# Reshaping the sync-queue DMAs that load query weights and expert rows in 32-row blocks

A Trainium2 kernel in raw Bass, reviewed for correctness before it was run.

## The reference

~~~python
import math
import jax
import jax.numpy as jnp
from jax import lax
import numpy as np
D_MODEL = 1024
BATCH = 1
SEQ = 512
DEPTH = 2
LRU_WIDTH = D_MODEL
LRU_BLOCKS = 8
LRU_BLOCK = LRU_WIDTH // LRU_BLOCKS
CONV_WIDTH = 4
LRU_C = 8.0
FOX_HEADS = 16
FOX_HEAD_DIM = D_MODEL // FOX_HEADS
FOX_WIDTH = FOX_HEADS * FOX_HEAD_DIM
FOX_BLOCK = 128
MLSTM_HEADS = 8
MLSTM_HEAD_DIM = D_MODEL // MLSTM_HEADS
MLSTM_WIDTH = MLSTM_HEADS * MLSTM_HEAD_DIM
MLSTM_CHUNK = 64
N_BRANCHES = 3
PEER_HEADS = 8
PEER_TOPK = 16
N_KEYS = 128
N_EXPERTS = N_KEYS * N_KEYS
PEER_QDIM = 256
PEER_HALF = PEER_QDIM // 2
PEER_BLOCK = 64
NORM_EPS = 1e-6
IN_SIZES = (LRU_WIDTH, 3 * FOX_WIDTH, FOX_HEADS, 3 * MLSTM_WIDTH, 2 * MLSTM_HEADS, MLSTM_WIDTH, N_BRANCHES * D_MODEL)
IN_COLS = LRU_WIDTH + 3 * FOX_WIDTH + FOX_HEADS + 3 * MLSTM_WIDTH + 2 * MLSTM_HEADS + MLSTM_WIDTH + N_BRANCHES * D_MODEL
kernel_name = 'hybrid_rglru_fox_mlstm_peer'
def rms_norm(x, w):
    xf = x.astype(jnp.float32)
    y = xf * lax.rsqrt(jnp.mean(xf * xf, axis=-1, keepdims=True) + NORM_EPS)
    return (y * w.astype(jnp.float32)).astype(x.dtype)
def head_layer_norm(h, w):
    mu = jnp.mean(h, axis=-1, keepdims=True)
    hc = h - mu
    var = jnp.mean(hc * hc, axis=-1, keepdims=True)
    return hc * lax.rsqrt(var + NORM_EPS) * w.astype(jnp.float32)
def split_columns(proj):
    cuts = []
    acc = 0
    for s in IN_SIZES[:-1]:
        acc += s
        cuts.append(acc)
    return jnp.split(proj, cuts, axis=-1)
def causal_depthwise_conv(x, w, b):
    S = x.shape[1]
    xp = jnp.pad(x, ((0, 0), (CONV_WIDTH - 1, 0), (0, 0)))
    y = xp[:, 0:S] * w[0] + b
    for k in range(1, CONV_WIDTH):
        y = y + xp[:, k:k + S] * w[k]
    return y
def rg_lru(x, wa, ba, wx, bx, lam):
    B, S, W = x.shape
    xb = x.reshape(B, S, LRU_BLOCKS, LRU_BLOCK)
    r = jax.nn.sigmoid(jnp.einsum('bsgi,gij->bsgj', xb, wa).reshape(B, S, W) + ba)
    i = jax.nn.sigmoid(jnp.einsum('bsgi,gij->bsgj', xb, wx).reshape(B, S, W) + bx)
    log_a = (-LRU_C * r * jax.nn.softplus(-lam)).astype(jnp.float32)
    a = jnp.exp(log_a)
    u = jnp.sqrt(-jnp.expm1(2.0 * log_a)) * (i * x).astype(jnp.float32)
    def combine(left, right):
        a1, b1 = left
        a2, b2 = right
        return a1 * a2, a2 * b1 + b2
    _, h = lax.associative_scan(combine, (a, u), axis=1)
    return h.astype(x.dtype)
def forgetting_attention(q, k, v, f_logit):
    B, S, H, d = q.shape
    f32 = jnp.float32
    qh = q.astype(f32).transpose(0, 2, 1, 3) * (d ** -0.5)
    kh = k.astype(f32).transpose(0, 2, 1, 3)
    vh = v.astype(f32).transpose(0, 2, 1, 3)
    c = jnp.cumsum(jax.nn.log_sigmoid(f_logit.astype(f32)), axis=1).transpose(0, 2, 1)
    kpos = jnp.arange(S)
    def block(j):
        start = j * FOX_BLOCK
        qb = lax.dynamic_slice_in_dim(qh, start, FOX_BLOCK, axis=2)
        cb = lax.dynamic_slice_in_dim(c, start, FOX_BLOCK, axis=2)
        qpos = start + jnp.arange(FOX_BLOCK)
        s = jnp.einsum('bhqd,bhkd->bhqk', qb, kh) + cb[..., :, None] - c[:, :, None, :]
        s = jnp.where(kpos[None, :] <= qpos[:, None], s, -jnp.inf)
        return jnp.einsum('bhqk,bhkd->bhqd', jax.nn.softmax(s, axis=-1), vh)
    o = lax.map(block, jnp.arange(S // FOX_BLOCK))
    return o.transpose(1, 0, 3, 2, 4).reshape(B, S, H * d).astype(q.dtype)
def mlstm_mixer(q, k, v, ig, fg, o_pre, norm_w):
    B, S, H, d = q.shape
    L = MLSTM_CHUNK
    nc = S // L
    f32 = jnp.float32
    def chunk4(t):
        return t.astype(f32).reshape(B, nc, L, H, d).transpose(1, 0, 3, 2, 4)
    def chunk3(t):
        return t.astype(f32).reshape(B, nc, L, H).transpose(1, 0, 3, 2)
    qc = chunk4(q)
    kc = chunk4(k) * (d ** -0.5)
    vc = chunk4(v)
    igc = chunk3(ig)
    lfc = chunk3(jax.nn.log_sigmoid(fg.astype(f32)))
    tril = jnp.arange(L)[:, None] >= jnp.arange(L)[None, :]
    def step(carry, inp):
        C, n, m = carry
        qb, kb, vb, ib, lb = inp
        b = jnp.cumsum(lb, axis=-1)
        dmat = jnp.where(tril, b[..., :, None] - b[..., None, :] + ib[..., None, :], -jnp.inf)
        inter = b + m[..., None]
        m_t = jnp.maximum(inter, jnp.max(dmat, axis=-1))
        w_ts = jnp.exp(dmat - m_t[..., None]) * jnp.einsum('bhtd,bhsd->bhts', qb, kb)
        dq = jnp.exp(inter - m_t)
        num = dq[..., None] * jnp.einsum('bhtd,bhde->bhte', qb, C) + jnp.einsum('bhts,bhse->bhte', w_ts, vb)
        den = dq * jnp.einsum('bhtd,bhd->bht', qb, n) + jnp.sum(w_ts, axis=-1)
        h = num / jnp.maximum(jnp.abs(den), jnp.exp(-m_t))[..., None]
        b_last = b[..., -1]
        g = b_last[..., None] - b + ib
        m_new = jnp.maximum(b_last + m, jnp.max(g, axis=-1))
        decay = jnp.exp(b_last + m - m_new)
        kw = kb * jnp.exp(g - m_new[..., None])[..., None]
        C_new = decay[..., None, None] * C + jnp.einsum('bhsd,bhse->bhde', kw, vb)
        n_new = decay[..., None] * n + jnp.sum(kw, axis=2)
        return (C_new, n_new, m_new), h
    init = (jnp.zeros((B, H, d, d), f32), jnp.zeros((B, H, d), f32), jnp.zeros((B, H), f32))
    _, hs = lax.scan(step, init, (qc, kc, vc, igc, lfc))
    h = hs.transpose(1, 0, 3, 2, 4).reshape(B, S, H, d)
    h = head_layer_norm(h, norm_w.reshape(H, d)).reshape(B, S, H * d)
    return (h * jax.nn.sigmoid(o_pre.astype(f32))).astype(q.dtype)
def token_mixer(xn, w_in, conv_w, conv_b, wa, ba, wx, bx, lam, fox_fb, m_ib, m_fb, m_nw,
                gate_b, w_br_lru, w_br_fox, w_br_mlstm, w_out):
    B, S, _ = xn.shape
    lru_in, fox_qkv, fox_f, ml_qkv, ml_if, ml_o, gate_in = split_columns(xn @ w_in)
    ya = rg_lru(causal_depthwise_conv(lru_in, conv_w, conv_b), wa, ba, wx, bx, lam)
    fqkv = fox_qkv.reshape(B, S, 3, FOX_HEADS, FOX_HEAD_DIM)
    yb = forgetting_attention(fqkv[:, :, 0], fqkv[:, :, 1], fqkv[:, :, 2], fox_f + fox_fb)
    mqkv = ml_qkv.reshape(B, S, 3, MLSTM_HEADS, MLSTM_HEAD_DIM)
    yc = mlstm_mixer(mqkv[:, :, 0], mqkv[:, :, 1], mqkv[:, :, 2],
                     ml_if[..., :MLSTM_HEADS] + m_ib, ml_if[..., MLSTM_HEADS:] + m_fb, ml_o, m_nw)
    g = jax.nn.sigmoid(gate_in + gate_b).reshape(B, S, N_BRANCHES, D_MODEL)
    merged = g[:, :, 0] * (ya @ w_br_lru) + g[:, :, 1] * (yb @ w_br_fox) + g[:, :, 2] * (yc @ w_br_mlstm)
    return merged @ w_out
def peer_ffn(x, wq, sub1, sub2, u_tab, v_tab):
    B, S, D = x.shape
    f32 = jnp.float32
    q = (x @ wq).reshape(B, S, PEER_HEADS, PEER_QDIM).astype(f32)
    s1 = jnp.einsum('bshd,nd->bshn', q[..., :PEER_HALF], sub1.astype(f32))
    s2 = jnp.einsum('bshd,nd->bshn', q[..., PEER_HALF:], sub2.astype(f32))
    v1, i1 = lax.top_k(s1, PEER_TOPK)
    v2, i2 = lax.top_k(s2, PEER_TOPK)
    cand = (v1[..., :, None] + v2[..., None, :]).reshape(B, S, PEER_HEADS, PEER_TOPK * PEER_TOPK)
    cidx = (i1[..., :, None] * N_KEYS + i2[..., None, :]).reshape(B, S, PEER_HEADS, PEER_TOPK * PEER_TOPK)
    top_s, pos = lax.top_k(cand, PEER_TOPK)
    idx = jnp.take_along_axis(cidx, pos, axis=-1)
    wgt = jax.nn.softmax(top_s, axis=-1)
    nb = S // PEER_BLOCK
    xb = x.reshape(B, nb, PEER_BLOCK, D).swapaxes(0, 1)
    ib = idx.reshape(B, nb, PEER_BLOCK, PEER_HEADS, PEER_TOPK).swapaxes(0, 1)
    wb = wgt.reshape(B, nb, PEER_BLOCK, PEER_HEADS, PEER_TOPK).swapaxes(0, 1)
    def block(args):
        xc, ic, wc = args
        act = jax.nn.gelu(jnp.einsum('bphkd,bpd->bphk', u_tab[ic], xc).astype(f32))
        coef = (wc * act).astype(x.dtype)
        return jnp.einsum('bphk,bphkd->bpd', coef, v_tab[ic])
    out = lax.map(block, (xb, ib, wb))
    return out.swapaxes(0, 1).reshape(B, S, D)
def setup_inputs(seed: int = 0) -> dict:
    key = jax.random.key(seed)
    ks = jax.random.split(key, 26)
    f32 = jnp.float32
    def nrm(k, shape, scale):
        return jax.random.normal(k, shape, f32) * scale
    a_pow = jax.random.uniform(ks[9], (DEPTH, LRU_WIDTH), f32, 0.9, 0.999)
    a0 = a_pow ** (1.0 / LRU_C)
    return {
        'x': nrm(ks[0], (BATCH, SEQ, D_MODEL), 1.0),
        'norm1_w': 1.0 + nrm(ks[1], (DEPTH, D_MODEL), 0.05),
        'w_in': nrm(ks[2], (DEPTH, D_MODEL, IN_COLS), D_MODEL ** -0.5),
        'lru_conv_w': nrm(ks[3], (DEPTH, CONV_WIDTH, LRU_WIDTH), CONV_WIDTH ** -0.5),
        'lru_conv_b': nrm(ks[4], (DEPTH, LRU_WIDTH), 0.02),
        'lru_wa': nrm(ks[5], (DEPTH, LRU_BLOCKS, LRU_BLOCK, LRU_BLOCK), LRU_BLOCK ** -0.5),
        'lru_ba': nrm(ks[6], (DEPTH, LRU_WIDTH), 0.02),
        'lru_wx': nrm(ks[7], (DEPTH, LRU_BLOCKS, LRU_BLOCK, LRU_BLOCK), LRU_BLOCK ** -0.5),
        'lru_bx': nrm(ks[8], (DEPTH, LRU_WIDTH), 0.02),
        'lru_lambda': jnp.log(a0) - jnp.log1p(-a0),
        'fox_fgate_b': jax.random.uniform(ks[10], (DEPTH, FOX_HEADS), f32, 1.0, 5.0),
        'mlstm_igate_b': nrm(ks[11], (DEPTH, MLSTM_HEADS), 0.1),
        'mlstm_fgate_b': jnp.linspace(3.0, 6.0, MLSTM_HEADS, dtype=f32)[None, :] + nrm(ks[12], (DEPTH, MLSTM_HEADS), 0.05),
        'mlstm_norm_w': 1.0 + nrm(ks[13], (DEPTH, MLSTM_WIDTH), 0.05),
        'merge_gate_b': nrm(ks[14], (DEPTH, N_BRANCHES * D_MODEL), 0.02),
        'w_br_lru': nrm(ks[15], (DEPTH, LRU_WIDTH, D_MODEL), LRU_WIDTH ** -0.5),
        'w_br_fox': nrm(ks[16], (DEPTH, FOX_WIDTH, D_MODEL), FOX_WIDTH ** -0.5),
        'w_br_mlstm': nrm(ks[17], (DEPTH, MLSTM_WIDTH, D_MODEL), MLSTM_WIDTH ** -0.5),
        'w_out': nrm(ks[18], (DEPTH, D_MODEL, D_MODEL), D_MODEL ** -0.5),
        'norm2_w': 1.0 + nrm(ks[19], (DEPTH, D_MODEL), 0.05),
        'peer_wq': nrm(ks[20], (DEPTH, D_MODEL, PEER_HEADS * PEER_QDIM), D_MODEL ** -0.5),
        'peer_subkeys1': nrm(ks[21], (DEPTH, N_KEYS, PEER_HALF), PEER_HALF ** -0.5),
        'peer_subkeys2': nrm(ks[22], (DEPTH, N_KEYS, PEER_HALF), PEER_HALF ** -0.5),
        'peer_u': nrm(ks[23], (DEPTH, N_EXPERTS, D_MODEL), D_MODEL ** -0.5),
        'peer_v': nrm(ks[24], (DEPTH, N_EXPERTS, D_MODEL), PEER_HEADS ** -0.5),
        'final_norm_w': 1.0 + nrm(ks[25], (D_MODEL,), 0.05),
    }
def reference(x, norm1_w, w_in, lru_conv_w, lru_conv_b, lru_wa, lru_ba, lru_wx, lru_bx, lru_lambda,
              fox_fgate_b, mlstm_igate_b, mlstm_fgate_b, mlstm_norm_w, merge_gate_b,
              w_br_lru, w_br_fox, w_br_mlstm, w_out, norm2_w,
              peer_wq, peer_subkeys1, peer_subkeys2, peer_u, peer_v, final_norm_w):
    for l in range(DEPTH):
        xn = rms_norm(x, norm1_w[l])
        x = x + token_mixer(xn, w_in[l], lru_conv_w[l], lru_conv_b[l], lru_wa[l], lru_ba[l],
                            lru_wx[l], lru_bx[l], lru_lambda[l], fox_fgate_b[l], mlstm_igate_b[l],
                            mlstm_fgate_b[l], mlstm_norm_w[l], merge_gate_b[l],
                            w_br_lru[l], w_br_fox[l], w_br_mlstm[l], w_out[l])
        hn = rms_norm(x, norm2_w[l])
        x = x + peer_ffn(hn, peer_wq[l], peer_subkeys1[l], peer_subkeys2[l], peer_u[l], peer_v[l])
    return rms_norm(x, final_norm_w)
_drawn_inputs = setup_inputs
def setup_inputs(seed=0):
    import zlib
    import numpy as np
    out = dict(_drawn_inputs(seed))
    spreads = {}
    factors = {'lru_ba': 4.087, 'lru_bx': 3.281, 'mlstm_igate_b': 64.0, 'merge_gate_b': 2.767}
    for name, (base, spread) in spreads.items():
        noise = np.random.default_rng([zlib.crc32(name.encode()), seed]).standard_normal(out[name].shape)
        drawn = base * np.exp(spread * noise) if base else spread * noise
        out[name] = jnp.asarray(drawn.astype(out[name].dtype))
    for name, factor in factors.items():
        out[name] = (out[name] * factor).astype(out[name].dtype)
    return out
~~~

## The kernel before

This version passed the check below.

Parts that the change does not touch are left out, as marked.

~~~python
from contextlib import ExitStack
from itertools import chain
import concourse.bass as bass
from concourse import mybir
import numpy as np
F32 = mybir.dt.float32
F32R = mybir.dt.float32r
I32 = mybir.dt.int32
U32 = mybir.dt.uint32
ALU = mybir.AluOpType
ACT = mybir.ActivationFunctionType
AX = mybir.AxisListType
ds = bass.ds
P = 128
SEQ = 512
D = 1024
DEPTH = 2
TT = SEQ // P
KC = D // P
EPS = 1e-6
FOX_H, FOX_D = 16, 64
ML_H, ML_D = 8, 128
CONV = 4
TOPK = 16
N_KEYS = 128
PEER_H = 8
SLOTS = PEER_H * TOPK
NEG = -1e30
C_LRU, C_FOX, C_FOXF = 0, D, D + 3 * D
C_ML = C_FOXF + FOX_H
C_MLI = C_ML + 3 * D
C_MLF = C_MLI + ML_H
C_O = C_MLF + ML_H
C_GATE = C_O + D
NROW = ML_H + FOX_H
I_ROW = 32
GATES = I_ROW + ML_H
DENSE = 3
ND = DENSE * P
SP_T = TT - 1
NCHUNK = N_KEYS
LEAD = 6
WROUNDS = 8 * DENSE
WB = 32
NB = ND // WB
KEPT = 2
SPILLED = NCHUNK // 4 - KEPT
NG = 6
ROUNDS = dict(LRU=2, FZ=1, FV=2, MA=4, FQ=3, MV=2, MB=4, MO=2, MQ=4, MC=4, OUT=2, WQ=4, UE=NCHUNK // 4, VE=NCHUNK // 4)
NROUND = sum(ROUNDS.values())
ROUND0 = {p: sum(list(ROUNDS.values())[:n]) for n, p in enumerate(ROUNDS)}
NSTREAM = 4 * ROUND0["UE"]
LOADS = {p: n for p, n in ROUNDS.items() if p not in ("WQ", "UE")}
NLOAD = sum(LOADS.values())
LOAD0 = {p: sum(list(LOADS.values())[:n]) for n, p in enumerate(LOADS)}
DRAINS = dict(N1=1)
for _p, _n in ROUNDS.items():
    DRAINS |= (dict(N2=1) if _p == "WQ" else {}) | ({_p: _n} if _p != "VE" else {})
DRAINS |= dict(ACC=1)
NDRAIN = sum(DRAINS.values())
# ... lines 61 to 63 left out
ROWS = [0] * (4 * LEAD + 14) + shares(18, 18) + shares(40, 32) + shares(54, 32) + shares(16, 8) \
    + [0] * 4 + shares(SLOTS, NCHUNK - 4)
assert len(ROWS) == 2 * NCHUNK and sum(ROWS[:NCHUNK]) == SLOTS
PV_COLS = {}
# ... lines 68 to 72 left out
PV = _at
PV_KEPT = PV_COLS["wgate"][0]
# ... lines 75 to 111 left out
LAST_C = [n for n, (kind, _) in enumerate(e for e in fox_steps() if e[0] in "CVY") if kind == "C"][-1]
def fox_beside():
    return [kind in "STV" for kind, _ in fox_steps()]
FILLS = {6: ["G00", "G01"], 7: ["M00", "M01"]}
# ... lines 116 to 119 left out
FILL = {name: b for b in FILLS for name in FILLS[b]}
def build(nc, x_in, w_stream, w_lru, pvec, nrows, fnorm, u_tab, v_tab, out):
    g_spill = nc.dram_tensor("g_spill", (NCHUNK // 4, P, 4 * ND), F32).ap()
    w_spill = nc.dram_tensor("w_spill", (NB, P, NCHUNK * WB), F32).ap()
    with ExitStack() as ctx:
        def sb(name, shape, dt=F32):
            return ctx.enter_context(nc.sbuf_tensor(name, shape, dt))
        def sem(name):
            return ctx.enter_context(nc.semaphore(name))
        bank = [ctx.enter_context(nc.psum_tensor(f"bank{b}", [P, SEQ], F32)) for b in range(2)]
        pair = ctx.enter_context(nc.psum_tensor("pair", [P, 2 * SEQ], F32))
        bank += [pair[:, 0:SEQ], pair[:, SEQ:2 * SEQ]]
        bank += [ctx.enter_context(nc.psum_tensor(f"bank{b}", [P, SEQ], F32)) for b in range(4, 8)]
# ... lines 133 to 153 left out
        w_lo = [sb(f"w_lo{b}", [P, D], F32R) for b in range(2)]
        ring = [sb(f"ring{s}", [P, D]) for s in range(4)]
        pv = sb("pv", [P, PV_KEPT])
        nwb = sb("nwb", [P, D])
# ... lines 158 to 183 left out
        first_expert = sb("first_expert", [P, 1])
        iota_k = sb("iota_k", [P, N_KEYS])
        iota_ki = sb("iota_ki", [P, N_KEYS], I32)
        rows = og[0:NROW, 0:5, :]
        cum = og[0:NROW, 5, :]
# ... lines 189 to 191 left out
        G_AT, M_AT = 32, 64
# ... lines 193 to 206 left out
        R = merged[:, 4:8, :]
        TI = [og[:, 0:4, :], merged[:, 0:4, :]]
        A = og[:, 4:8, :]
        TH = qk
# ... lines 211 to 216 left out
        E = att[:, 0:4096].rearrange("p (a s n) -> p a s n", a=2, s=4)
# ... lines 218 to 229 left out
        ahead = [bflat[:, 2304 + n * D:2304 + (n + 1) * D] for n in range(2)]
        value_rows = [[ahead[0], ahead[1], ring[0][:, :], ring[1][:, :]], [ring[(s + 2) % 4][:, :] for s in range(4)]]
        raw = [ring[0], ring[1], hn[:, SP_T, :], x_last]
        HH = PEER_H // 2
        HS = SLOTS // 2
# ... lines 235 to 249 left out
        win = [a[:, 0:4 * (NB - 1) * WB].rearrange("p (b i t) -> p b i t", b=NB - 1, t=WB) for a in win_at]
        hot = [qk[:, 2 * b:2 * b + 2, :].rearrange("p z (t n) -> p z t n", n=N_KEYS) for b in range(2)]
        hot1, hot2 = ([hot[b][:, z, :, :] for b in range(2)] for z in range(2))
        pickT = bank[6][:, 0:3 * P].rearrange("p (a k) -> p a k", a=3)
# ... lines 254 to 266 left out
        def dcol(buf, at):
            return buf[:, ds(at, 1)]
        subk = pcol("sub", 0, 2 * P).rearrange("p (a n) -> p a n", a=2)
        x_loaded = sem("x_loaded")
# ... lines 271 to 284 left out
        w_loaded = [sem(f"w_loaded{q}") for q in range(4)]
        wq_ready = [sem(f"wq_ready{s}") for s in range(4)]
        u_ready = [sem(f"u_ready{s}") for s in range(4)]
        out_done = sem("out_done")
        out_ready = sem("out_ready")
# ... lines 290 to 293 left out
        work = [dict(N1=(1, 1), G=(1, int(b == 0)), LRU=(2, 2), COLS=(1, int(b == 3)),
                     FQ=(4, (8, 8, 16, 22)[b]), MQ=(4, (4, 4, 6, 6)[b]), N2=(1, 1), WQ=(4, 1),
                     UT=(DENSE, int(b == 2)), UW=(WROUNDS, 2 * int(b < 2)), ACC=(1, 1))
                for b in range(4)]
        drained += [Count(drained_sem[4 + b], {p: n for p, n in work[b].items() if p != "UT"}, 1) for b in range(4)]
        filled = {4 + b: Count(sem(f"filled{4 + b}"), {p: n for p, n in work[b].items() if p not in ("ACC", "N1", "N2")}) for b in range(4)}
        one = lambda *names: {n: (1, 1) for n in names}
        layer_done = Count(sem("layer_done"), one("L"), 1)
        each_tile = dict(N1=(1, TT), N2=(1, TT))
        square_done = Count(sem("square_done"), dict(N1=(1, 2 * TT), N2=(1, 2 * TT)))
        ms_ready = Count(sem("ms_ready"), each_tile)
        sd_ready = Count(sem("sd_ready"), each_tile)
        rstd_ready = Count(sem("rstd_ready"), each_tile)
        diag_ready = Count(sem("diag_ready"), dict(N1=(1, TT)))
        xt_filled = Count(sem("xt_filled"), dict(N1=(1, KC), N2=(1, KC)))
        out_tile = Count(sem("out_tile"), dict(OUT=(1, TT - 1)))
        value_tile = Count(sem("value_tile"), dict(VE=(1, DENSE - 1)))
        nwc_loaded = sem("nwc_loaded")
        xh_ready = Count(sem("xh_ready"), dict(N1=(1, KC), N2=(1, KC)))
        split = dict(G=(1, 1), **{p: (n, 4) for p, n in ROUNDS.items() if p != "VE"})
        vsplit = dict(VE=(ROUNDS["VE"], 4))
        hi_done = Count(sem("hi_done"), split)
        split_ready = Count(sem("split_ready"), split)
        turned = Count(sem("turned"), dict(UE=(ROUNDS["UE"], 4)))
        vhi_done = Count(sem("vhi_done"), vsplit)
        vlo_ready = [Count(sem(f"vlo_ready{b}"), dict(VE=(ROUNDS["VE"], 2))) for b in range(2)]
        y_hi_ready = Count(sem("y_hi_ready"), dict(LRU=(2, 1), FQ=(4, 2), MQ=(4, 1), MC=(4, 1)))
        y_lo_ready = Count(sem("y_lo_ready"), dict(LRU=(1, 2), FQ=(4, 1), MQ=(4, 1), MC=(4, 1)))
        hn_ready = Count(sem("hn_ready"), dict(N2=(1, TT)))
        hn1_ready = Count(sem("hn1_ready"), one("N2"))
        zexp_in = Count(sem("zexp_in"), one("P", "G"))
        zexp_out = Count(sem("zexp_out"), one("P", "G"))
        rows_ready = Count(sem("rows_ready"), dict(G=(1, 3)))
        tap_ready = Count(sem("tap_ready"), dict(LRU=(2, 4)))
        th_free = Count(sem("th_free"), dict(LRU=(1, 1)))
        xc_free = Count(sem("xc_free"), dict(LRU=(1, 1)))
        la_ready = Count(sem("la_ready"), dict(LRU=(2, 1)))
        ea_ready = Count(sem("ea_ready"), dict(LRU=(2, 2)))
        q_ready = Count(sem("q_ready"), dict(LRU=(2, 1)))
        sq_ready = Count(sem("sq_ready"), dict(LRU=(2, 1)))
        lru_done = Count(sem("lru_done"), dict(LRU=(2, 1)), 1)
        merged_ready = Count(sem("merged_ready"), dict(MB=(4, 2), MC=(4, 2)), 1)
        sel_ready = Count(sem("sel_ready"), dict(FQ=(4, 1), MQ=(4, 2)))
        srow_ready = Count(sem("srow_ready"), dict(FQ=(4, 16)))
        prob_ready = Count(sem("prob_ready"), dict(FQ=(4, 16)), 2)
        rinv_ready = Count(sem("rinv_ready"), dict(FQ=(4, 16)))
        gdm_ready = Count(sem("gdm_ready"), dict(MQ=(4, 2)))
        dec_ready = Count(sem("dec_ready"), dict(MQ=(4, 8)))
        wts_ready = Count(sem("wts_ready"), dict(MQ=(4, 8)))
        h_ready = Count(sem("h_ready"), dict(MQ=(4, 2)))
        y7_hi_ready = Count(sem("y7_hi_ready"), one("MQ"))
        y7_lo_ready = Count(sem("y7_lo_ready"), one("MQ"))
        hc_ready = Count(sem("hc_ready"), dict(MQ=(4, 2)))
        hsq_ready = Count(sem("hsq_ready"), dict(MQ=(4, 2)))
        dsq_ready = Count(sem("dsq_ready"), dict(MQ=(4, 2)))
        dev_ready = Count(sem("dev_ready"), dict(MQ=(4, 2)))
        ml_y = Count(sem("ml_y"), dict(MQ=(4, 2)), 2)
        og_done = Count(sem("og_done"), dict(MO=(2, 4)))
        best_done = Count(sem("best_done"), dict(WQ=(4, 1)), 1)
        wsm_in = Count(sem("wsm_in"), dict(T=(TT, 1)))
        wsm_out = Count(sem("wsm_out"), dict(T=(TT, 1)))
        chosen = Count(sem("chosen"), dict(T=(DENSE, 1)))
        eidx_ready = Count(sem("eidx_ready"), dict(T=(1, 2)))
        ones_ready = Count(sem("ones_ready"), dict(UW=(WROUNDS, 4)))
        hot_ready = Count(sem("hot_ready"), dict(UW=(WROUNDS, 4)))
        g_used = Count(sem("g_used"), dict(U=(1, SLOTS), V=(1, SLOTS)))
        gact_ready = Count(sem("gact_ready"), one("V"))
        cf_ready = Count(sem("cf_ready"), vsplit)
        ch_ready = Count(sem("ch_ready"), vsplit)
        cl_ready = Count(sem("cl_ready"), vsplit)
        dve_step = Count(sem("dve_step"), dict(
            P=(1, 17), GE=(1, 1), LRU=(1, 32), G=(1, 22), FQ=(4, 16), MQ=(4, 6),
            WQ=(3, 82)))
        last_key_step = Count(sem("last_key_step"), dict(REST=(1, 80)))
        choose_step = Count(sem("choose_step"), dict(T=(DENSE, 69)))
        sparse_step = Count(sem("sparse_step"), dict(S=(1, 73)))
        dve_total = dve_step.total
        def stand(eng):
            eng.sem_inc(waits_taken, 1)
        def rnd(L, phase, i):
            return L * NROUND + i + ROUND0[phase]
        def loaded(L, phase, i):
            return 16 * (L * NLOAD + i + LOAD0[phase]) + 16
        def sums(count, L, name):
            return count[FILL[name]].at(L, "MQ", 0, FILLS[FILL[name]].index(name) + 1)
        def sums_of(count, L, what, p, i):
            first = int(what in "GM")
            name = f"{what}{first}{p}"
            return count[FILL[name]].at(L, "MQ", 0, 6 * i + (FILLS[FILL[name]].index(name) + 1 - 6 * first))
        TILES = dict(N1=(SP_T, 0, 1, 2), N2=(0, 1, 2, 3))
        TURN_BANK = dict(N1=[4, 5, 6, 7, 0, 1, 2, 3], N2=list(range(8)))
        def drnd(L, phase, i):
            return L * NDRAIN + i + DRAIN0[phase]
        def slots_done(L, phase, i, n):
            return 4 * rnd(L, phase, i) + (n + 4)
        def turned_rows(buf, t):
            return buf[:, t, :].rearrange("p (c q b) -> p q c b", q=4, b=32)
        def rows_by_block(t):
            return x[:, t, :].rearrange("p (q c b) -> p q c b", q=4, b=32)
        block = ctx.enter_context(nc.Block())
        @block.sync
        def _(sp):
            sp.dma_start(x[:, :, :], x_in.rearrange("(t p) d -> p t d", p=P)).then_inc(x_loaded, 16)
            def load_round(L, r, src, crossed=0):
                for s in range(4):
                    sp.wait_ge(proj_done, 4 * (L * NROUND + r) + (s + 1 if s > 1 else s + crossed + 1))
                    sp.dma_start(ring[s][:, :], src(s)).then_inc(w_ready[s], 16)
            def query_round(L, i):
                for s in range(4):
                    sp.wait_ge(proj_done, slots_done(L, "WQ", i, s - 3))
                    src = w_stream[L * NSTREAM + (4 * i + (4 * ROUND0["WQ"] + s))].rearrange("(k b) n -> b k n", b=32)
                    for q in range(4):
                        sp.dma_start(ring[s][32 * q:32 * q + 32, :].rearrange("b (k n) -> b k n", k=4),
                                     src[:, :, 256 * q:256 * q + 256]).then_inc(wq_ready[s], 16)
            def load_expert(L, i, s):
                src = u_tab[ds(L * N_KEYS * N_KEYS + 4 * P * i + s * P, P), :].rearrange("(e a) d -> a e d", a=32)
                for q in range(4):
                    sp.dma_start(raw[s][32 * q:32 * q + 32, :].rearrange("a (e d) -> a e d", e=4),
                                 src[:, :, 256 * q:256 * q + 256]).then_inc(u_ready[s], 16)
            def expert_round(L, i, store=True):
                for s in range(4):
                    sp.wait_ge(turned.sem, turned.at(L, "UE", i, s - 3))
                    load_expert(L, i, s)
                    if store:
                        store_gelu(L, i - 1, s)
            def load_value(L, i, s, later=1):
                sp.dma_start(value_rows[later][s], v_tab[ds(L * N_KEYS * N_KEYS + 4 * P * i + s * P, P), :])\
                    .then_inc(w_ready[s], 16)
            def store_gelu(L, i, s):
                sp.wait_ge(drained_sem[s], drnd(L, "UE", i) + 2)
                sp.dma_start(g_spill[ds(i, 1), :, s * ND:(s + 1) * ND].rearrange("o p n -> (o p) n"), gst[s])\
                    .then_inc(g_stored[s], 16)
            def load_gelu(L, i, z):
                sp.dma_start(gin[z], g_spill[ds(i, 1), :, :].rearrange("o p (s n) -> (o p) s n", s=4))\
                    .then_inc(g_loaded[z], 16)
            def load_weights(i, q):
                sp.dma_start(win[q].rearrange("p b i t -> p b (i t)"),
                             w_spill[0:NB - 1, :, ds(4 * WB * i, 4 * WB)].rearrange("b p n -> p b n")).then_inc(w_loaded[q], 16)
            with sp.Fori(0, DEPTH) as L:
                load_round(L, 0, lambda s: w_stream[L * NSTREAM + s], 2)
                with sp.Fori(1, ROUND0["FZ"]) as r:
                    load_round(L, r, lambda s: w_stream[L * NSTREAM + (4 * r + s)])
                load_round(L, ROUND0["FZ"], lambda s: w_stream[L * NSTREAM + (4 * (ROUND0["FQ"] - 1) + s)])
                with sp.Fori(ROUND0["FV"], ROUND0["FQ"]) as r:
                    load_round(L, r, lambda s: w_stream[L * NSTREAM + (4 * r + (s - 4))])
                with sp.Fori(ROUND0["FQ"], ROUND0["WQ"]) as r:
                    load_round(L, r, lambda s: w_stream[L * NSTREAM + (4 * r + s)])
                with sp.Fori(0, ROUNDS["WQ"]) as i:
                    query_round(L, i)
                for s in range(2):
                    sp.wait_ge(split_ready.sem, split_ready.at(L, "UE", 0, s - 3))
                    load_expert(L, 0, s)
                load_expert(L, 0, 2)
                sp.wait_ge(proj_done, slots_done(L, "UE", 0, 0))
                load_expert(L, 0, 3)
                with sp.Fori(1, LEAD + 1) as i:
                    expert_round(L, i)
                def block_out(b, z):
                    for w in range(2):
                        sp.wait_ge(drained_sem[4 + w], drained[4 + w].at(L, "UW", 4 * b, 4 * z + 4))
                        stand(sp)
                    sp.dma_start(w_spill[ds(2 * b + z, 1), :, :].rearrange("o p n -> (o p) n"), wst_at[z])\
                        .then_inc(w_stored[z], 16)
                with sp.Fori(0, NB // 2 - 1) as b:
                    for z in range(2):
                        expert_round(L, 4 * b + (LEAD + 1 + 2 * z))
                        expert_round(L, 4 * b + (LEAD + 2 + 2 * z))
                        block_out(b, z)
                b = NB // 2 - 1
                expert_round(L, 4 * b + LEAD + 1)
                expert_round(L, 4 * b + LEAD + 2)
                block_out(b, 0)
                for i in range(4 * b + LEAD + 3, SPILLED + 1):
                    expert_round(L, i)
                sp.wait_ge(chosen.sem, chosen.at(L, "T", DENSE - 1, 1))
                load_value(L, SPILLED, 0, 0)
                load_value(L, SPILLED, 1, 0)
                for i in range(SPILLED + 1, ROUNDS["UE"]):
                    expert_round(L, i, store=False)
                for z in range(2):
                    sp.wait_ge(w_stored[z], 16 * (NB // 2 - z) * (L + 1) + 16)
                load_weights(SPILLED, 0)
                for s in range(2, 4):
                    sp.wait_ge(turned.sem, turned.at(L, "UE", ROUNDS["UE"] - 1, s - 1))
                    load_value(L, SPILLED, s, 0)
                load_weights(SPILLED + 1, 1)
                for s in range(2):
                    sp.wait_ge(split_ready.sem, split_ready.at(L, "UE", ROUNDS["UE"] - 1, s + 3))
                    load_value(L, SPILLED + 1, s)
                sp.wait_ge(proj_done, slots_done(L, "UE", ROUNDS["UE"] - 1, 4))
                for i in range(2):
                    load_weights(i, KEPT + i)
                for s in range(2, 4):
                    sp.wait_ge(proj_done, slots_done(L, "VE", 1, s - 3))
                    load_value(L, SPILLED + 1, s)
                for s in range(4):
                    sp.wait_ge(g_stored[s], 16 * SPILLED * (L + 1) + 16)
                stand(sp)
                def value_round(i, y, weights=True):
                    sp.wait_ge(cf_ready.sem, cf_ready.at(L, "VE", i, -4))
                    load_gelu(L, i - KEPT, y % 2)
                    if weights:
                        load_weights(i + (2 - KEPT), y)
                    for s in range(4):
                        sp.wait_ge(proj_done, slots_done(L, "VE", i, s - 3))
                        load_value(L, i - KEPT, s)
                with sp.Fori(0, (ROUNDS["VE"] - 4) // 4) as k:
                    for y in range(4):
                        value_round(4 * k + (2 + y), y)
                for y in range(2):
                    value_round(ROUNDS["VE"] - 2 + y, y, False)
            sp.wait_ge(layer_done.sem, DEPTH + 1)
            sp.dma_start(nwb[:, :], fnorm.partition_broadcast(P)).then_inc(fnw_loaded, 16)
            for t in range(TT):
                sp.wait_ge(out_ready, t + 1)
                sp.dma_start(out[t * P:(t + 1) * P, :], hn[:, t, :]).then_inc(out_done, 16)
            sp.wait_ge(out_done, 16 * TT)
        @block.gpsimd
        def _(pool):
            nc.gpsimd.memset(ident[:, :], 0.0).then_inc(pool_step, 1)
            nc.gpsimd.memset(mask_q[:, :], 0.0).then_inc(pool_step, 1)
            nc.gpsimd.memset(mask_k[:, :], 0.0).then_inc(pool_step, 1)
            nc.gpsimd.memset(ones[:, :], 1.0).then_inc(pool_step, 1)
            nc.gpsimd.memset(inv[:, :], 1.0 / P).then_inc(pool_step, 1)
            nc.gpsimd.iota(iota_i[:, :], pattern=[[1, TOPK]], base=0, channel_multiplier=0).then_inc(pool_step, 1)
            nc.gpsimd.iota(iota_ki[:, :], pattern=[[1, N_KEYS]], base=0, channel_multiplier=0).then_inc(pool_step, 1)
            nc.gpsimd.memset(q_scale[:, :], FOX_D ** -0.5).then_inc(pool_step, 1)
            pool.wait_ge(pool_step, 8)
            nc.gpsimd.affine_select(out=ident[:, :], in_=ident[:, :], compare_op=ALU.not_equal, fill=1.0,
# ... lines 523 to 543 left out
            def expert_low(L, r, s):
                pool.wait_ge(hi_done.sem, hi_done.at(L, "UE", r, s + 1))
                nc.gpsimd.tensor_tensor(w_lo[s % 2][:, :], ring[2 + s % 2][:, :], w_hi[s % 2][:, :].bitcast(F32), ALU.subtract)\
                    .then_inc(split_ready.sem, 1)
            def value_low(L, r, s):
                pool.wait_ge(vhi_done.sem, vhi_done.at(L, "VE", r, s + 1))
                nc.gpsimd.tensor_tensor(w_lo[s % 2][:, :], value_rows[min(r, 1)][s], w_hi[s % 2][:, :].bitcast(F32), ALU.subtract)\
                    .then_inc(vlo_ready[s % 2].sem, 1)
            def split_parts(b, src, n, L, ph, i, k):
                stand(pool)
                nc.gpsimd.tensor_tensor(w_hi[b][:, 0:n], src, ones[:, 0:1].to_broadcast([P, n]), ALU.mult)\
                    .then_inc(hi_done.sem, 1)
                pool.wait_ge(hi_done.sem, hi_done.at(L, ph, i, k + 1))
                nc.gpsimd.tensor_tensor(w_lo[b][:, 0:n], src, w_hi[b][:, 0:n].bitcast(F32), ALU.subtract)\
                    .then_inc(split_ready.sem, 1)
            def split_round(L, ph, i, slots=range(4)):
                for s in slots:
                    if ph == "WQ":
                        pool.wait_ge(wq_ready[s], 64 * (ROUNDS["WQ"] * L + i) + 64)
                    else:
                        pool.wait_ge(w_ready[s], loaded(L, ph, i))
                    pool.wait_ge(proj_done, slots_done(L, ph, i, s - 1))
                    split_parts(s % 2, ring[s][:, :], D, L, ph, i, s)
            def split_rounds(L, ph):
                with pool.Fori(0, ROUNDS[ph]) as i:
                    split_round(L, ph, i)
            with pool.Fori(0, DEPTH) as L:
# ... lines 571 to 582 left out
                def forget_rows(i):
                    nc.gpsimd.tensor_copy(sel[:, :, :], ident[:, ds(4 * i + ML_H, 4)]
                                          .unsqueeze(2).to_broadcast([P, 4, P])).then_inc(sel_ready.sem, 1)
                split_round(L, "FZ", 0)
# ... lines 587 to 616 left out
                split_rounds(L, "OUT")
                split_rounds(L, "WQ")
                with pool.Fori(0, LEAD + 2) as r:
                    for c in range(4):
                        expert_low(L, r, c)
                n, used = 0, 0
                for c in range(4 * (LEAD + 2), 2 * NCHUNK):
# ... lines 624 to 627 left out
                    if c == 4 * LEAD + 11:
                        pool.wait_ge(eidx_ready.sem, eidx_ready.at(L, "T", 0, 2))
                        for n in range(NG):
                            gather(L, u_tab, n)
                        n = NG
                    for _ in range(used):
                        if n < 2 * SLOTS:
                            gather(L, u_tab if n < SLOTS else v_tab, n)
                            n += 1
                    used = ROWS[c]
                assert n == 2 * SLOTS
        @block.tensor
        def _(pe):
# ... lines 641 to 760 left out
            with pe.Fori(0, DEPTH) as L:
# ... lines 762 to 796 left out
                for i in range(4):
# ... lines 798 to 803 left out
                    for (kind, u), dense in zip(fox_steps(), fox_beside()):
# ... lines 805 to 830 left out
                        elif kind == "V":
                            pe.wait_ge(drained_sem[6], drained[6].at(L, "FQ", i, u + 1))
                            fill_wait(7, L, "FQ", i, n7)
                            for kb in range(t + 1):
                                mm = nc.tensor.matmul(bank[7][:, 0:FOX_D], pT[:, u % 2, kb * P:(kb + 1) * P],
                                                      v_sb[:, kb, ds(4 * FOX_D * i + FOX_D * h, FOX_D)],
                                                      start=(kb == 0), stop=(kb == t))
                            mm.then_inc(filled[7].sem, 1)
# ... lines 839 to 873 left out
                def num_den(i, p):
                    at = 2 * P * i + P * p
                    for name in (f"num{i}{p}", f"den{i}{p}"):
# ... lines 877 to 884 left out
                        mm.then_inc(filled[b].sem, 1)
                def mean(i, p, name, src, ready):
                    b = FILL[name]
                    pe.wait_ge(ready.sem, ready.at(L, "MQ", i, p + 1))
                    sum_wait(name)
                    nc.tensor.matmul(bank[b][:, :], inv[:, :], src[:, p, :], start=True, stop=True)\
                        .then_inc(filled[b].sem, 1)
                for s in range(4):
# ... lines 893 to 964 left out
                with pe.Fori(0, 4) as i:
                    for s in range(4):
                        project(L, "WQ", i, s, query_parts, (0, 2, 4, 6, 1, 3, 5, 7) if s == 0 else None)
                    for s in range(4):
                        pe.wait_ge(drained_sem[s], drnd(L, "WQ", i) + 2)
                        fill_wait(4 + s, L, "WQ", i, 0)
                        for t in range(TT):
                            mm = nc.tensor.matmul(bank[4 + s][:, t * P:(t + 1) * P], qk[:, s, t * P:(t + 1) * P],
# ... lines 973 to 995 left out
                for d in range(DENSE):
                    pe.wait_ge(chosen.sem, chosen.at(L, "T", d, 1))
                    if d == 0:
                        pe.wait_ge(drained_sem[6], drained[6].at(L, "WQ", ROUNDS["WQ"] - 1, 1))
                    else:
                        pe.wait_ge(hot_ready.sem, hot_ready.at(L, "UW", 8 * d, 0))
# ... lines 1002 to 1069 left out
        def _(act):
# ... lines 1071 to 1120 left out
            def merge_gates(L, ph, branch, begun=0):
                with act.Fori(begun, 4) as i:
                    for j in range(2):
                        gate(L, ph, branch, i, j)
                    if ph == "MC":
                        act.wait_ge(merged_ready.sem, merged_ready.at(L, "MC", i, 2))
                        nc.scalar.copy(m_hi[:, ds(2 * i, 2), :], merged[:, ds(2 * i, 2), :]).then_inc(y_hi_ready.sem, 1)
            with act.Fori(0, DEPTH) as L:
                act.wait_ge(layer_done.sem, layer_done.at(L, "L", 0, 0))
# ... lines 1130 to 1214 left out
                for i in range(4):
                    n7 = beside = 0
                    todo = []
                    for (kind, u), dense in zip(fox_steps(), fox_beside()):
# ... lines 1219 to 1236 left out
                        if kind == "Y":
# ... lines 1238 to 1240 left out
                            act.wait_ge(drained_sem[7], drained[7].at(L, "FQ", i, n7))
                            nc.scalar.copy(y_hi[:, ds(2 * i + u, 1), :], yT[:, ds(2 * i + u, 1), :])\
                                .then_inc(y_hi_ready.sem, 1)
                        if todo and (kind == "V" or (kind == "T" and u == 0) or (kind == "S" and u < 2)):
# ... lines 1245 to 1354 left out
                with act.Fori(0, 4) as i:
                    for s in range(4):
                        proj_wait(L, "WQ", i, s)
                        nc.scalar.copy(qk[:, s, :], bank[s][:, :]).then_inc(drained_sem[s], 1)
                    for s in range(4):
                        act.wait_ge(filled[4 + s].sem, filled[4 + s].at(L, "WQ", i, 1))
                        if s == 0:
                            act.wait_ge(best_done.sem, best_done.at(L, "WQ", i, 0))
                        nc.scalar.copy(keys[:, 4 * s:4 * s + 4, :], bank[4 + s][:, :].rearrange("p (t n) -> p t n", t=TT))\
                            .then_inc(drained_sem[4 + s], 1)
# ... lines 1365 to 1367 left out
                def expert_high(i, s):
                    act.wait_ge(turned.sem, turned.at(L, "UE", i, s + 1))
                    act.wait_ge(proj_done, slots_done(L, "UE", i, s - 1))
                    nc.scalar.copy(w_hi[s % 2][:, :], ring[2 + s % 2][:, :]).then_inc(hi_done.sem, 1)
                def value_high(i, s, later=1):
                    act.wait_ge(w_ready[s], loaded(L, "VE", i))
# ... lines 1374 to 1446 left out
        def _(dve):
            V = nc.vector
# ... lines 1449 to 1529 left out
            def merge(L, ph):
                with dve.Fori(0, 4) as i:
                    merge_round(L, ph, i)
            def low_part(L, ph, i, lo, src, hi, n):
                dve.wait_ge(y_hi_ready.sem, y_hi_ready.at(L, ph, i, n))
                V.tensor_tensor(lo[:, ds(2 * i, 2), :], src[:, ds(2 * i, 2), :], hi[:, ds(2 * i, 2), :].bitcast(F32),
                                ALU.subtract).then_inc(y_lo_ready.sem, 1)
            dve.wait_ge(consts_ready, 5)
            token_factors(0, lambda k: None)
            with dve.Fori(0, DEPTH) as L:
# ... lines 1540 to 1833 left out
                stand(dve)
                def top16(c, src, val, idx, groups, g0=0):
                    def step(what):
                        for g in groups:
                            c.step(what(g))
                        c.wait()
                        stand(dve)
                    yield step(lambda g: V.max(val[:, g, 0:8], src[:, g - g0, :]))
                    yield step(lambda g: V.max_index(idx[:, g, 0:8], val[:, g, 0:8], src[:, g - g0, :]))
                    yield step(lambda g: V.match_replace(src[:, g - g0, :], val[:, g, 0:8], src[:, g - g0, :], NEG * 1e8))
                    yield step(lambda g: V.max(val[:, g, 8:16], src[:, g - g0, :]))
                    yield step(lambda g: V.max_index(idx[:, g, 8:16], val[:, g, 8:16], src[:, g - g0, :]))
                LAST = ROUNDS["WQ"] - 1
                def best_keys(c, i, t0, t1):
                    yield from top16(c, keys, kval, kidx, [TT * s + t for s in range(4) for t in range(t0, t1)])
                    if isinstance(i, int):
                        return
                    for dst, src in ((vals, kval), (idxf, kidx)):
                        by_tile = src.rearrange("p (s t) n -> p t s n", t=TT)
                        c.step(V.tensor_copy(dst[:, t0:t1, ds(4 * i, 4), :],
                                             by_tile[:, t0:t1, :, :]))
                    c.wait()
                    stand(dve)
                    yield
                def keys_wait(i):
                    for s in range(4):
                        dve.wait_ge(drained_sem[4 + s], drained[4 + s].at(L, "WQ", i, 1))
                    stand(dve)
                with dve.Fori(0, LAST) as i:
                    c = Chain(dve, dve_step, L, "WQ", i)
                    keys_wait(i)
                    for _ in best_keys(c, i, 0, TT):
# ... lines 1866 to 1872 left out
                def choose(t, w):
# ... lines 1874 to 1876 left out
                    i4 = idxf[:, t, :, :].rearrange("p (h a) n -> p h a n", a=2)
                    new = PEER_H - PEER_H // ROUNDS["WQ"]
                    last_v, last_i = (k.rearrange("p (h a t) n -> p t h a n", a=2, t=TT)[:, t, :, :, :] for k in (kval, kidx))
                    c.step(V.tensor_copy(idx_p[:, 0:new, :, :], i4[:, 0:new, :, :]))
# ... lines 1881 to 1889 left out
                    for part in range(2):
# ... lines 1891 to 1925 left out
                        if sparse:
                            c.step(V.tensor_scalar(e2[:, ks], e2[:, ks], first_expert[:, :], None, ALU.add))
                            c.wait()
                            V.scalar_tensor_tensor(out=eidx[:, ks], in0=e1[:, ks], scalar=float(N_KEYS), in1=e2[:, ks],
                                                   op0=ALU.mult, op1=ALU.add).then_inc(eidx_ready.sem, 1)
                        yield
# ... lines 1932 to 1950 left out
                KEYS_PIECES = 5
                PIECES = 2 * 14 + 2
                BEFORE_SOFT = PIECES - 1
# ... lines 1954 to 1956 left out
                def turn(n):
                    dve.wait_ge(u_ready[n % 4], 64 * (NCHUNK // 4 * L + n // 4 + 1))
                    dve.wait_ge(split_ready.sem, split_ready.at(L, "UE", 0, n - 1))
                    V.transpose(ring[2 + n % 2][:, :].rearrange("p (c e a) -> p c e a", c=KC, e=4),
                                raw[n % 4][:, :].rearrange("p (e c b) -> p c e b", e=4, b=32)).then_inc(turned.sem, 1)
                turn(0)
                keys_wait(LAST)
# ... lines 1964 to 1980 left out
                def one_hots(k, s):
# ... lines 1982 to 1987 left out
                    for z in range(2):
                        ins = V.tensor_tensor(hot[b][:, z, :, :], pickT[:, z, at:at + 4].unsqueeze(2).to_broadcast([P, 4, N_KEYS]),
                                              iota_k[:, :].unsqueeze(1).to_broadcast([P, 4, N_KEYS]), ALU.is_equal)
                    ins.then_inc(ones_ready.sem, 1)
                def landed(n):
# ... lines 1993 to 2051 left out
                for n in range(NCHUNK):
# ... lines 2053 to 2060 left out
                    if n + 1 < NCHUNK:
                        if n % 2 == 0:
                            value_low((n + 1) // 4, (n + 1) % 4)
                        coefs_low((n + 1) // 4, (n + 1) % 4)
                V.tensor_scalar(first_expert[:, :], first_expert[:, :], float(N_KEYS * N_KEYS), None, ALU.add)\
                    .then_inc(layer_done.sem, 1)
                dve.wait_ge(g_used.sem, g_used.at(L, "V", 0, SLOTS))
# ... lines 2068 to 2119 left out
def kernel(x, norm1_w, w_in, lru_conv_w, lru_conv_b, lru_wa, lru_ba, lru_wx, lru_bx, lru_lambda,
# ... lines 2121 to 2146 left out
    arrays = {
        "x_in": np.ascontiguousarray(np.asarray(x)[0]),
        "w_stream": np.stack(stream),
        "w_lru": np.concatenate(lru),
        "pvec": np.stack(pvs),
        "nrows": np.stack([np.asarray(a) for L in range(DEPTH) for a in (norm1_w[L], norm2_w[L])]),
        "fnorm": np.asarray(final_norm_w),
        "u_tab": np.asarray(peer_u).reshape(-1, D),
        "v_tab": np.asarray(peer_v).reshape(-1, D),
    }
    nc = bacc.Bacc("TRN2", target_bir_lowering=False, num_devices=1)
    args = [nc.dram_tensor(n, a.shape, mybir.dt.from_np(a.dtype), kind="ExternalInput").ap() for n, a in arrays.items()]
    out = nc.dram_tensor("out", (SEQ, D), F32, kind="ExternalOutput").ap()
# ... lines 2160 to 2163 left out
~~~

## The change

The query weights and the expert rows reach SBUF in a blocked layout: partition group q holds columns 256q to 256q+255 of the DRAM rows, and the four 32-row groups lie side by side along the free dimension. The change builds the same layout from four DMAs that each fill all 128 partitions of one 256-column strip, instead of four DMAs that each fill 32 partitions across the whole row. The blocking moves to the DRAM side of the access pattern, so each transfer spans every partition. Semaphores, waits and consumers stay as they were.

~~~diff
--- before.py
+++ after.py
@@ -400,17 +400,17 @@
                     sp.dma_start(ring[s][:, :], src(s)).then_inc(w_ready[s], 16)
             def query_round(L, i):
                 for s in range(4):
                     sp.wait_ge(proj_done, slots_done(L, "WQ", i, s - 3))
-                    src = w_stream[L * NSTREAM + (4 * i + (4 * ROUND0["WQ"] + s))].rearrange("(k b) n -> b k n", b=32)
-                    for q in range(4):
-                        sp.dma_start(ring[s][32 * q:32 * q + 32, :].rearrange("b (k n) -> b k n", k=4),
-                                     src[:, :, 256 * q:256 * q + 256]).then_inc(wq_ready[s], 16)
+                    src = w_stream[L * NSTREAM + (4 * i + (4 * ROUND0["WQ"] + s))]
+                    for k in range(4):
+                        sp.dma_start(ring[s][:, 256 * k:256 * k + 256],
+                                     src[32 * k:32 * k + 32, :].rearrange("b (q n) -> q b n", q=4)).then_inc(wq_ready[s], 16)
             def load_expert(L, i, s):
-                src = u_tab[ds(L * N_KEYS * N_KEYS + 4 * P * i + s * P, P), :].rearrange("(e a) d -> a e d", a=32)
-                for q in range(4):
-                    sp.dma_start(raw[s][32 * q:32 * q + 32, :].rearrange("a (e d) -> a e d", e=4),
-                                 src[:, :, 256 * q:256 * q + 256]).then_inc(u_ready[s], 16)
+                for e in range(4):
+                    src = u_tab[ds(L * N_KEYS * N_KEYS + 4 * P * i + (s * P + 32 * e), 32), :]
+                    sp.dma_start(raw[s][:, 256 * e:256 * e + 256], src.rearrange("a (q d) -> q a d", q=4))\
+                        .then_inc(u_ready[s], 16)
             def expert_round(L, i, store=True):
                 for s in range(4):
                     sp.wait_ge(turned.sem, turned.at(L, "UE", i, s - 3))
                     load_expert(L, i, s)
~~~

## The check

The check is the build for the chip, then a run in the instruction-level simulator with its race detector on. The run must end, and the outputs must be finite and agree with the reference within bounds. The ways it can end:

A. it passes
B. a data race: two accesses to the same memory (SBUF, PSUM or DRAM) that nothing orders, a PSUM bank conflict among them
C. a semaphore race: a wait that different increments can meet, or an increment or clear that is not ordered with a wait and can change what the wait sees
D. deadlock or hang: instructions wait on each other for ever, whether the build finds the cycle, the simulator stops, or the run times out
E. NaN or inf turns up in an output or on the way
F. wrong values: finite, but they differ from the reference by more than the check allows
G. a read of memory that was never written or still holds another tile's data, or an access out of bounds
H. the build refuses the kernel: no space, an operand or instruction that the hardware rules do not allow, or a check of the builder such as low-precision accumulation
I. the chip stops the program with an error

## The review, before the run

**Layout, query weights.** The old code put `w[32k+b, 256q+n]` at `ring[s][32q+b, 256k+n]`. The new source is `src[32 * k:32 * k + 32, :].rearrange("b (q n) -> q b n", q=4)`. Walked in order, element (q, b, n) is `w[32k+b, 256q+n]`. The destination `ring[s][:, 256 * k:256 * k + 256]` walks partition 32q+b, column 256k+n. The two placements are identical.

**Layout, experts.** The old `(e a) d -> a e d` with a=32 reads row 32e+a. The new slice starts at `s * P + 32 * e` and takes 32 rows. Element (q, a, d) is row 32e+a, column 256q+d, and lands at partition 32q+a, column 256e+d. `turn` reads `raw` as `p (e c b)`, with 256 columns per e, so it still matches.

**Coverage and bounds.** Four strips of 256 columns by 128 partitions fill the whole [128, 1024] buffer, so nothing is left unwritten. The last expert row offset within a round is 3·128 + 96 + 31 = 511, inside the 512 rows that `4 * P * i` steps. `raw[2]` is `hn[:, SP_T, :]`, and both it and `x_last` were already indexed as two-dimensional views, so the column slice is legal.

**Semaphores.** Each slot still issues four DMAs of 16, so 64 per load. The pool waits `64 * (ROUNDS["WQ"] * L + i) + 64` on `wq_ready[s]`. `turn` waits `64 * (NCHUNK // 4 * L + n // 4 + 1)` on `u_ready[n % 4]`. Both are full counts of all four DMAs, so it does not matter that one strip now touches every partition. A consumer that waited for 16 or 32 would have been exposed, but neither visible wait does that.

**Reuse of buffers.** The waits before the loads are unchanged. `turned.at(L, "UE", i, s - 3)` is 4i+s-3 within the layer, exactly the turn of chunk 4(i-1)+s, the last reader of `raw[s]`. The first loads of the phase keep their `split_ready` and `proj_done` waits. The union of bytes written after each wait is the same as before, so no new read-write pair arises.

**Writes in flight together.** The four DMAs of one slot now share partitions but own disjoint 1 KiB column strips. They do not overlap, and they need no order among themselves. The DRAM sources are inputs that nobody writes.

**Numerics and dtype.** This is still an fp32 to fp32 copy with no arithmetic. No PSUM bank is involved.

**Least trusted place.** The two sides of each DMA have different shapes: destination [128, 256], source [4, 32, 256]. Both hold 32,768 elements and both walk 128 runs of 1 KiB. Every other visible DMA is written with matching shapes, some with explicit reshapes such as `"o p n -> (o p) n"`. If the builder demanded equal shapes, it would refuse this one. The source cannot be merged to [128, 256], because q steps 256 elements and b steps 1024.

The Trainium skill's DMA page ("DMA: Bandwidth & Descriptors") treats the two access patterns as independent. It derives the engine count from the outermost dim of each, and it recommends doing such blocking on the DRAM side. The same page warns against an SBUF pattern whose later dim steps partitions. The written destination avoids that, since dim 0 is the full 128 partitions. A builder that re-split the destination to match would reintroduce it.

By that page's divisor rule, the outer dims 4 and 128 give four engines instead of sixteen. That costs speed only, since the semaphore still ends at the full 16.

**Address expressions.** `L * N_KEYS * N_KEYS + 4 * P * i + (s * P + 32 * e)` adds only a constant to the earlier form. It serves both the looped and the unrolled rounds. Slicing a dynamically indexed `w_stream` adds a static offset, as the old column slice did.

Only the shape mismatch stays open, and the evidence leans towards acceptance by element count.

Chances: A 0.66, B 0.02, C 0.01, D 0.02, E 0.01, F 0.04, G 0.02, H 0.21, I 0.01.

Forecast: A

## The result

The version failed with a semaphore race.

~~~text
SemaphoreRace: Activation (I-25026) waits for semaphore $109 w_ready0 >= 496, which can be met by SP (I-1987) (incremented it to 496) and also by SP (I-2138) (incremented it to 512): on hardware the wait may pass after either.
~~~

## The repair

A later version passed the same check. Against the failing version:

~~~diff
--- before.py
+++ after.py
@@ -473,18 +473,19 @@
                 for z in range(2):
                     sp.wait_ge(w_stored[z], 16 * (NB // 2 - z) * (L + 1) + 16)
                 load_weights(SPILLED, 0)
                 for s in range(2, 4):
                     sp.wait_ge(turned.sem, turned.at(L, "UE", ROUNDS["UE"] - 1, s - 1))
                     load_value(L, SPILLED, s, 0)
                 load_weights(SPILLED + 1, 1)
                 for s in range(2):
                     sp.wait_ge(split_ready.sem, split_ready.at(L, "UE", ROUNDS["UE"] - 1, s + 3))
+                    sp.wait_ge(w_ready[s], loaded(L, "VE", 0))
                     load_value(L, SPILLED + 1, s)
                 sp.wait_ge(proj_done, slots_done(L, "UE", ROUNDS["UE"] - 1, 4))
                 for i in range(2):
                     load_weights(i, KEPT + i)
                 for s in range(2, 4):
                     sp.wait_ge(proj_done, slots_done(L, "VE", 1, s - 3))
                     load_value(L, SPILLED + 1, s)
                 for s in range(4):
                     sp.wait_ge(g_stored[s], 16 * SPILLED * (L + 1) + 16)
~~~

## Why

**Which wait.** The message names `w_ready0 >= 496`. In `LOADS`, the rounds before `VE` add up to 2+1+2+4+3+2+4+2+4+4+2 = 30, so `LOAD0["VE"]` is 30 and `loaded(0, "VE", 0)` is 16·30 + 16 = 496. This is the Activation wait `act.wait_ge(w_ready[s], loaded(L, "VE", i))` for slot 0 of value round 0 in the first layer.

**Which increments.** The increment to 496 comes from `load_value(L, SPILLED, 0, 0)`, which fills `ahead[0]`. The increment to 512 comes from slot 0 of `load_value(L, SPILLED + 1, s)`, which fills `ring[2]`. The buffers differ but the semaphore is the same.

**What stands between them on SP.** SP issues the first load, then expert round 31 (`SPILLED` is 30). It then waits on `w_stored`, on `turned` and on `split_ready.at(L, "UE", ROUNDS["UE"] - 1, s + 3)`. None of these is a wait on `w_ready[0]`. None shows that Activation has used value round 0, since `split_ready` for the expert phase only covers expert chunks. If the first load is still in flight when the second is issued, their sixteen increments each can mix and 496 no longer means that `ahead[0]` has landed.

**Why the earlier version passed.** These lines were the same there. The only order was indirect. The `split_ready` wait follows the turning of chunks of round 31 (the first three for slot 0, all four for slot 1), and `turn` follows `u_ready`. So SP's second load came after the expert DMAs of those chunks had completed, and SP had issued them behind the first value load.

The Trainium skill's page "DMA: Bandwidth & Descriptors" says an engine's semaphore increment lands only after every earlier write of that engine. It also says an HWDGE copy uses the largest k ≤ 16 that divides the slowest dims of both sides.

- The value load has 128 rows on both sides, so k = 16.
- The old expert DMA had 32 and 32, so k = 16. Its completion covered all sixteen engines of the value load.
- The new expert DMA has 128 in SBUF and 4 in DRAM (the `q` of `"a (q d) -> q a d"`), so k = 4. Its completion says nothing of the other twelve engines.

The reshape thus removed an ordering that another semaphore had been relying on.

**The repair.** The one added line, `sp.wait_ge(w_ready[s], loaded(L, "VE", 0))`, makes SP see 496 before it issues the load that goes on to 512. All sixteen increments of the first load are then in before any of the second can start, so the Activation wait has one meaning. This cures the fault. It cannot block for ever, because the load it waits for was issued earlier on SP and depends on nothing later. It stands inside `for s in range(2)`, so slot 1, which has the same pattern, is covered as well.

Slots 2 and 3 need no such line. Their second loads stand behind `slots_done(L, "VE", 1, s - 3)`, the same form that `value_round` uses to wait for the previous value in the slot to be consumed. The reshaped DMAs were left as they were, so the layout and the unequal shapes were not at fault.

**Not settled.** The output does not print the engine counts the checker assumed. The k = 16 to k = 4 account is inferred from the skill page's rule and from the fact that only these DMA shapes changed between a pass and a failure. Whether slot 1 would have been reported next was not run.

## On a chip

It could do harm: Activation might pass 496 on a mixture of increments and read rows of `ahead[0]` that have not landed, which gives wrong values with no error. The Trainium skill's DMA page reports just this on trn2 for two DMAs in flight on one semaphore. How often the first load would really be that late is not shown.

## The review in hindsight

The review found the decisive fact and dismissed it: "the outer dims 4 and 128 give four engines instead of sixteen. That costs speed only, since the semaphore still ends at the full 16." That holds for the semaphores of the changed DMAs. It assumed that no other transfer on SP's queue took its order from their completion.

The semaphore step looked only at `wq_ready` and `u_ready`. `w_ready` was never traced, though its lines are printed. `load_value(L, SPILLED, 0, 0)` and `load_value(L, SPILLED + 1, s)` both increment `w_ready[0]`, and SP has no `w_ready` wait and no value-round `proj_done` wait between them. Asking what ordered those two would have led to the expert DMAs of round 31, and so to their engine count.

The layout and coverage checks were right, and so was the reuse check for the buffers that the changed DMAs fill; its "no new read-write pair arises" did not reach the value rows in `ahead[0]`. The 0.21 on a refused build was misplaced, since the build accepted the unequal shapes. C was given 0.01.

## What to carry to other kernels

When a DMA's shape changes, work out its engine count before and after, and treat a drop as a change in ordering as well as in speed. A completion that covered all sixteen engines may have been the only thing that put an earlier DMA on the same queue before a later one. For each semaphore that several DMAs increment, find the wait that proves one DMA's full increment complete before the next DMA is issued, unless every wait on the semaphore is for the total of all the DMAs that can be in flight on it, as with `u_ready` here. If there is none, wait on that semaphore itself.
